# A change to a kernel

A Trainium2 kernel in raw Bass. Each change is traced through the code before it is run; then its result is given, and at the end why.

## The inputs

From the reference program:

~~~python
D_MODEL = 1024
BATCH = 1
SEQ = 256
DEPTH = 1
HEAD_DIM = 64
SWA_HEADS = 8
SWA_KV_HEADS = 2
SWA_WINDOW = 128
SWA_BLOCK = 128
RNN_WIDTH = D_MODEL
RNN_BLOCKS = 16
RNN_BLOCK_WIDTH = RNN_WIDTH // RNN_BLOCKS
RNN_CONV = 4
RGLRU_C = 8.0
MOBA_HEADS = 8
MOBA_BLOCK = 256
MOBA_TOPK = 3
NUM_BUCKETS = 32
MAX_DISTANCE = 2048
D_FF = 2816
FFN_CONV = 3
RMS_EPS = 1e-6
NEG_INF = -1e30
N_BRANCH = 3
SWA_Q = SWA_HEADS * HEAD_DIM
SWA_KV = SWA_KV_HEADS * HEAD_DIM
MOBA_W = MOBA_HEADS * HEAD_DIM
IN_WIDTHS = (SWA_Q, SWA_KV, SWA_KV, RNN_WIDTH, RNN_WIDTH, MOBA_W, MOBA_W, MOBA_W, N_BRANCH * D_MODEL)
IN_OFFSETS = tuple(sum(IN_WIDTHS[:i + 1]) for i in range(len(IN_WIDTHS) - 1))
D_IN = sum(IN_WIDTHS)
D_MIX = SWA_Q + RNN_WIDTH + MOBA_W
DEPTH_2 = 2
MEM_LEN = 256
CONV_D = D_MODEL
CONV_K = 31
N_HEADS = 8
V_DIM = 2 * HEAD_DIM
QK_D = N_HEADS * 2 * HEAD_DIM
ATTN_D = N_HEADS * V_DIM
Q_BLOCK = 128
N_BUCKETS = 32
MAX_DISTANCE_2 = 128
POOL_WINDOWS = (2, 4, 8, 16)
X_HEADS = 4
def setup_inputs(seed=0):
    out = dict(first_inputs(seed))
    for name, value in second_inputs(seed + 1).items():
        if name != "x":
            out[name + "_2"] = value
    return out
def setup_inputs(seed=0):
    import zlib
    import numpy as np
    out = dict(_drawn_inputs(seed))
    spreads = {}
    factors = {'norm_mix': 5.022,
     'norm_ffn': 2.702,
     'qnorm_a': 8.0,
     'knorm_a': 8.0,
     'sinks': 8.0,
     'rnn_conv_b': 7.56,
     'rnn_gate_a_b': 8.0,
     'rnn_gate_x_b': 8.0,
     'qnorm_c': 8.0,
     'knorm_c': 8.0,
     'ffn_conv_b': 6.599,
     'conv_dw_b_2': 2.894,
     'conv_ln_b_2': 6.385,
     'attn_lam_2': 5.036}
    for name, (base, spread) in spreads.items():
        noise = np.random.default_rng([zlib.crc32(name.encode()), seed]).standard_normal(out[name].shape)
        drawn = base * np.exp(spread * noise) if base else spread * noise
        out[name] = __import__('jax').numpy.asarray(drawn.astype(out[name].dtype))
    for name, factor in factors.items():
        out[name] = (out[name] * factor).astype(out[name].dtype)
    return out
~~~

## The kernel

This version passes the check below. Parts that the changes do not touch are left out, as marked.

~~~python
import math
from contextlib import ExitStack
import concourse.bass as bass
from concourse import mybir
F32 = mybir.dt.float32
F32R = mybir.dt.float32r
ALU = mybir.AluOpType
ACT = mybir.ActivationFunctionType
AX_X = mybir.AxisListType.X
P = 128
T = 256
TT = T // P
D = 1024
NF = D // P
# ... lines 15 to 20 stand in the diff
CONV_K = 31
RNN_K = 4
FFN_K = 3
LAYERS = 2
UNIT_KT = 4
COLS = 256
RAW = 6
# ... lines 28 to 32 left out
W_IN_1 = dict(qa=(0, 512), ka=(512, 128), va=(640, 128), xr=(768, 1024), yr=(1792, 1024), qc=(2816, 512),
# ... lines 34 to 36 left out
ROW_TILES = []
# ... lines 38 to 40 left out
        at = 0
# ... lines 42 to 60 left out
def plan(stop=None):
# ... lines 62 to 69 left out
    def add(kind, **k):
        S.append((kind, k))
    def gemm(w, col, kts, x, evac, ft0=0, form="F", cols=COLS, side=(), src=None, **k):
# ... lines 73 to 76 left out
        for j in range(n):
            nk = min(per, kts - j * per)
# ... lines 79 to 92 left out
        for kind, k in S:
# ... lines 94 to 96 left out
        for kind, k in S:
# ... lines 98 to 100 left out
        for kind, k in S:
# ... lines 102 to 109 left out
    def split(buf, gen, src, fts=NF, ft0=0, **k):
# ... lines 111 to 158 left out
        if cfg in ("swa", "moba"):
# ... lines 160 to 181 left out
        pending.append(dict(key=key, form=form, v=xv[0], **k))
# ... lines 183 to 202 left out
        first, second, sums = mod_vector(n, initial, 2 * n)
        first_mods += [first, on_pe.pop(0), second] + behind
        behind = [sums]
    first_mods += on_pe + behind + [("mod_sum", dict(first=0, count=2 * NF, s=initial))]
    S += first_mods[:8]
    add("params", part=0)
# ... lines 209 to 214 stand in the diff
    x_stats("b1x")
    add("adapt", key="b1h", rstd="b1x", shift=0, scale=1, norm="norm_mix", after=None, v=0)
    def z1(name, j, evac, form="F", cols=COLS, **k):
        gemm("w_in", W_IN_1[name][0] + j * COLS, NF, ("H", "b1h"), evac, form=form, cols=cols, **k)
    waiting, normed = [], []
    def qk_units(name, n, dst, gain):
        for j in range(n):
            s = new_stat()
            normed.append(s)
            b = len(normed) % 2
            k = dict(dst=dst, ft=2 * j, b=b, before=normed[-3] if len(normed) > 2 else None)
# ... lines 226 to 231 left out
            waiting.append(dict(dst=dst, ft=2 * j, gain=gain, s=s, b=b))
# ... lines 233 to 280 left out
    def mod_slots(chunks):
        slots, behind = [], []
        for n in chunks:
            s = new_stat()
            first, second, sums = mod_vector(n, s, 0)
            slots += [[first], [second] + behind]
            behind = [sums, ("mod_sum", dict(first=2 * n, count=2, s=s))]
        return slots + [behind]
    add("hankel", which=0, l=0, after=None)
    xy, swa_in, moba_in = collect(inputs_xy), collect(inputs_swa), collect(inputs_moba)
    moba_in = spread(moba_in, attention("swa", 4))
    moba_in.append(("hankel", dict(which=1, l=0, after=("scores", "swa", 3))))
    xr_units = 1 + max(i for i, (kind, _) in enumerate(xy) if kind == "evac_xr")
    S += xy[:xr_units]
    def oa_part():
        split("G", "oa", "qa", fts=4)
        merge_ab()
    oa = collect(oa_part)
    moba = attention("moba", 4)
    first = len(moba) * 3 // 7
    rest = xy[xr_units:] + swa_in + moba_in + spread(oa, moba[:first])
    rest = spread(rest, rnn_slots())
    rest += spread(collect(merge_b), moba[first:])
# ... lines 304 to 307 left out
    begin = [i for i, (kind, _) in enumerate(rest) if kind == "unit"][20]
# ... lines 309 to 355 left out
    def mixer(l):
# ... lines 357 to 371 left out
        def queries_pool():
            after = readers.get("G")
# ... lines 374 to 432 left out
    def cross(l):
# ... lines 434 to 443 left out
        heads = attention(f"cross{l}", 4)
# ... lines 445 to 475 left out
def build(nc, a, out, scratch, marks, final, stop=None):
    steps, splits, raws, stat_before = plan(stop)
    ctx = ExitStack()
    sb = lambda name, shape, dt=F32: ctx.enter_context(nc.sbuf_tensor(name, shape, dt))
    RAWB = sb("raw_weights", [P, RAW, UNIT_KT, COLS])
    WH, WL = sb("weights_hi", [P, SPLIT, UNIT_KT, COLS], F32R), sb("weights_lo", [P, SPLIT, UNIT_KT, COLS], F32R)
    X, Y = sb("x_res", [P, NF, T]), sb("y", [P, NF, T])
    SQ = sb("squares", [P, NF, T])
    RX, RY, RQ = sb("rstd_x", [P, T]), sb("rstd_y", [P, T]), sb("rstd_q", [P, 2, T])
    RT = sb("rstd_tok", [P, TT])
    ASQ = sb("small_squares", [P, 2, 2, T])
    CT = sb("param_cols", [P, NCOLS])
    HALFB = sb("half_gate_bias", [P, 2 * NF])
    MODC = sb("mod_cols", [P, 48])
    ACC = sb("mod_partial", [P, 2, COLS])
    CC, SP4, QG = sb("silu_c", [P, NF]), sb("softplus4", [P, NF]), sb("qk_gains", [P, 4])
    ONES, IDENT, FLIP, HEADS = (sb(n, [P, P]) for n in ("ones", "ident", "flip", "headsum"))
    EPS = sb("eps", [P, 4])
    LAM, SINK = sb("neg_lam", [P, LAYERS]), sb("neg_sinks", [P, 8])
    NM, DEN, RD, ES = sb("neg_max", [P, 4]), sb("den", [P, 4]), sb("rden", [P, 4]), sb("sink_exp", [P, 4])
    HH, HL = sb("h_hi", [P, NF, T], F32R), sb("h_lo", [P, NF, T], F32R)
    def overlay(**shapes):
        with ExitStack() as c:
            return {n: c.enter_context(nc.sbuf_tensor(n, *(s if isinstance(s, tuple) else (s,)), F32)
                                       if not isinstance(s, tuple) else nc.sbuf_tensor(n, s[0], s[1]))
                    for n, s in shapes.items()}
    R = F32R
    o_set = overlay(rows=[P, len(ROW_TILES), P], xtok=[P, TT, D], onehot=[33, 3, LINE], relb=[33, 24],
                    lines=[8, 3, LINE], lamb=[P, LAYERS * 4 * HD], lamp=[P, LAYERS * 2, HD], lams=[P, LAYERS * 2],
# ... lines 505 to 522 left out
    RT8 = sb("adapt_gain", [P, NF])
    MGS = {"b1": SQ[:], "m": o_m["pu"][:]}
    last_x = max([k["v"] for kind, k in steps if kind == "residual"], default=0)
    n_pairs = 1 + max([k["id"] for kind, k in steps if kind.startswith("evac")], default=-1)
    last_pairs = [p for p in (n_pairs - 2, n_pairs - 1) if p >= 0]
    GP = ctx.enter_context(nc.psum_tensor("gemm_ps", [P, 2, 2, 512], F32))
    PB = ctx.enter_context(nc.psum_tensor("misc_ps", [P, 4, 512], F32))
    GPF = GP[:].rearrange("p a b c -> p (a b c)")
    PBF = PB[:].rearrange("p a b -> p (a b)")
    STAT = PB[:, 3, :]
# ... lines 533 to 539 stand in the diff
        "pe_setup", "pool_setup"]
    sems = {n: ctx.enter_context(nc.semaphore(n)) for n in names}
    count = {}
    def up(name, reached=None, by=1):
        count[name] = count.get(name, 0) + by
        if reached is not None:
            marks[reached] = (name, count[name])
        return count[name]
    def mark(reached, name):
        marks[reached] = (name, count[name])
    def at(*reached):
        assert reached in marks or not final, reached
        return marks.get(reached, (None, 1))[1]
# ... lines 553 to 563 left out
    BUF = {"x": X, "y": Y, "qa": o_b1["qa"], "ka": o_b1["ka"], "qc": o_b1["qc"], "kc": o_b1["kc"], "va": o_b1["va"],
# ... lines 565 to 578 left out
    def att(cfg, i):
        if cfg in ("swa", "moba"):
# ... lines 581 to 583 left out
            return dict(maps=2, q=[q[64 * m:64 * m + 64, i, :] for m in (0, 1)],
                        k=[k[64 * m:64 * m + 64, kt, :] for m in (0, 1)],
                        v=[[v[:, b, vcol(m):vcol(m) + HD] for b in (0, 1)] for m in (0, 1)],
                        hank=o_b1["hank1"], head=[2 * i, 2 * i + 1], E=o_b1["e1"][:, i % 2], PT=o_b1["pt1"], o=q[:, i, :],
                        causal=True, pack="pair", hname=("hank", 0 if cfg == "swa" else 1, 0))
        l = int(cfg[-1])
        if cfg[:4] == "diff":
            q, k, v = o_m["q"], o_m["k"], o_m["v"]
            return dict(maps=2, q=[q[64 * m:64 * m + 64, i, :] for m in (0, 1)],
                        k=[k[64 * m:64 * m + 64, i, :] for m in (0, 1)],
                        v=[[v[:, b, i * P:(i + 1) * P] for b in (0, 1)]], hank=o_m["hank2"], head=[i, i],
                        E=o_m["e2"], PT=o_m["pt2"], o=q[:, i, :], causal=True, pack="diff", hname=("hank", 2, l))
        q, k, v = o_c["xq"], o_c["xk"], o_c["xv"]
        return dict(maps=1, q=[[q[:, 2 * i + f, :] for f in (0, 1)]], k=[[k[:, 2 * i + f, :] for f in (0, 1)]],
                    v=[[v[:, b, (2 * i + f) * P:(2 * i + f + 1) * P] for b in (0, 1)] for f in (0, 1)],
                    hank=None, E=o_c["e3"], PT=o_c["pt3"], o=q[:, 2 * i:2 * i + 2, :], causal=False, pack="cross",
                    hname=None)
    def scores_at(c, qt, m, nk):
        return PB[:, qt, 0:nk] if c["maps"] == 1 else PB[:, m, P * qt:P * qt + nk]
# ... lines 603 to 606 left out
    def ready_of(k):
        src, f, gen = k["src"], k["f"], k["gen"]
# ... lines 609 to 627 left out
    def _(sp):
        c_cols = bass.AP(tensor=a["c"].tensor, offset=a["c"].offset, ap=[[1, P], [P, NF]])
        sp.dma_start(o_set["c_cols"][:], c_cols, allow_slow_non_contiguous=True).then_inc(sems["c_in"], 16)
        up("c_in", ("c_in",), by=16)
        src = {"norm_mix": a["norm_mix"], "norm_ffn": a["norm_ffn"], "b_mod": a["b_mod"],
# ... lines 633 to 640 left out
        def load_rows(tiles, sem, mark):
            for i in tiles:
                for name, at_, n in ROW_TILES[i][1]:
                    if name == "qk_gain":
                        for j, g in enumerate(("qnorm_a", "knorm_a", "qnorm_c", "knorm_c")):
                            for h in range(2):
                                sp.dma_start(o_set["rows"][at_ + j:at_ + j + 1, i, h * HD:(h + 1) * HD], a[g]).then_inc(sems["rows_in2"], 16)
                                up("rows_in2", by=16)
                        continue
                    ap = src[name]
                    first = used.get(name, 0)
                    used[name] = first + n
                    flat = bass.AP(tensor=ap.tensor, offset=ap.offset + first * P, ap=[[P, n], [1, P]])
                    sp.dma_start(o_set["rows"][at_:at_ + n, i, :], flat).then_inc(sems[sem], 16)
                    up(sem, mark, by=16)
        for u in raws:
            r = u["raw"]
            if r == RAW:
                sp.dma_start(IDENT[:], a["ident"]).then_inc(sems["ident_in"], 16)
                up("ident_in", ("ident",), by=16)
                load_rows((0,), "rows_in", ("rows",))
                sp.dma_start(o_set["xtok"][:], a["x"][0].rearrange("(t p) d -> p t d", p=P)).then_inc(sems["x_in"], 16)
                up("x_in", ("xtok",), by=16)
                sp.dma_start(FLIP[:], a["flip"]).then_inc(sems["consts_in"], 16)
                up("consts_in", by=16)
                sp.dma_start(HEADS[:], a["headsum"]).then_inc(sems["consts_in"], 16)
                up("consts_in", ("consts",), by=16)
            if r == 2 * NF + 3:
                load_rows(range(1, len(ROW_TILES)), "rows_in2", ("rows2",))
            if r >= RAW:
                sp.wait_ge(*done(("free", r - RAW)))
            w = W_DRAM[u["w"]](u).rearrange("(k p) n -> p k n", p=P)
            if u["src"] == "mod":
                sp.dma_start(mod_raw(r), w[:, :, u["col"]:u["col"] + P]).then_inc(sems[f"raw_landed{r % RAW}"], 16)
                up(f"raw_landed{r % RAW}", ("landed", r), by=16)
                continue
            w = w[:, u["kt0"]:u["kt0"] + u["nkt"], :]
            dst = RAWB[:, r % RAW, 0:u["nkt"], :] if u["src"] == "dup" else unit_of(RAWB, r % RAW, u)
            sem = f"raw_landed{r % RAW}"
            if u["src"] == "dup":
                for g in range(4):
                    c = u["col"] + (g // 2) * HD
                    sp.dma_start(dst[:, :, g * HD:(g + 1) * HD], w[:, :, c:c + HD]).then_inc(sems[sem], 16)
                    up(sem, ("landed", r), by=16)
            else:
                sp.dma_start(dst, w[:, :, u["col"]:u["col"] + u["cols"]]).then_inc(sems[sem], 16)
                up(sem, ("landed", r), by=16)
        sp.wait_ge(sems["act_setup"], at("otok"))
        sp.dma_start(out[0].rearrange("(t p) d -> p t d", p=P), o_o["otok"][:]).then_inc(sems["y_out"], 16)
        sp.wait_ge(sems["y_out"], up("y_out", by=16))
    @block.tensor
    def _(pe):
        state = dict(att=None, scores=None)
# ... lines 694 to 696 left out
        def pe_unit(u):
# ... lines 698 to 705 left out
            ps = GP[:, u["pair"] % 2, :, :]
# ... lines 707 to 723 left out
        def pe_window(k):
            ps, u, g = STAT.rearrange("p (a t) -> p a t", a=2), BUF["pt"], k["g"]
            stat_free(k["s"])
            pe.wait_ge(*done(("tm", "pt", k["l"], g * COLS)))
            pe.wait_ge(sems["windows_in"], at("win", k["l"]))
# ... lines 729 to 736 left out
                pe.wait_ge(sems["ident_in"], at("ident"))
                pe.wait_ge(sems["rows_in"], at("rows"))
# ... lines 739 to 747 left out
            pe.wait_ge(sems["x_in"], at("xtok"))
# ... lines 749 to 775 left out
        def pe_bias(k):
            pe.wait_ge(sems["bias_in"], at("bias_in"))
# ... lines 778 to 784 left out
        def pe_stat(k):
            squares = o_c["msq"] if k["key"].endswith("cm") else SQ
            stat_free(k["s"])
            pe.wait_ge(sems["vec_setup"], at("ones"))
# ... lines 789 to 801 left out
        def pe_rstd_cols(k):
            stat_free(k["s"])
            src = o_c["rm"] if k["key"].endswith("cm") else RX
            pe.wait_ge(sems["act_norm"], at("rstd", k["key"]))
            for t in range(TT):
                mm = pe.transpose(STAT[:, t * P:(t + 1) * P], src[:, t * P:(t + 1) * P], IDENT[:])
            mm.then_inc(sems["pe_norm"], 1)
            up("pe_norm", ("rt_ps", k["s"]))
        def pe_qk_norm(k):
            stat_free(k["s"])
            pe.wait_ge(sems["act_drain"], at("asq", k["dst"], k["ft"]))
            pe.wait_ge(sems["consts_in"], at("consts"))
            mm = pe.matmul(STAT[:, :], HEADS[:], ASQ[:, k["b"]].rearrange("p a t -> p (a t)"), start=True, stop=True)
            mm.then_inc(sems["pe_norm"], 1)
            up("pe_norm", ("stat", k["s"]))
# ... lines 817 to 828 stand in the diff
            elif k["cfg"][:4] == "diff":
                pe.wait_ge(sems["vec_drain"], at("fm", "q", int(k["cfg"][-1]), k["i"] // 2 * 2))
            else:
                pe.wait_ge(sems["vec_drain"], at("fm", "xq", int(k["cfg"][-1]), 2 * k["i"]))
                pe.wait_ge(sems["vec_drain"], at("fm", "xk", int(k["cfg"][-1]), 6))
            for qt in range(2):
                nk = P * (qt + 1) if c["causal"] else T
                for m in range(c["maps"]):
                    ps = scores_at(c, qt, m, nk)
                    if c["pack"] == "cross":
                        for f in (0, 1):
# ... lines 840 to 847 stand in the diff
            c, m = att(k["cfg"], k["i"]), k["m"]
            pe.wait_ge(sems["vec_attn"], at("probs", k["cfg"], k["i"]))
            if m:
                pe.wait_ge(sems["act_attn"], at("pt", k["cfg"], k["i"], 0))
            elif state["att"] is not None:
                pe.wait_ge(sems["vec_attn"], at("o_raw", *state["att"]))
                if state["att"][0][:4] == "diff":
                    pe.wait_ge(sems["act_attn"], at("o_sq", *state["att"]))
            for kb in (0, 1):
                for qt in ((0, 1) if kb == 0 or c["pack"] == "cross" else (1,)):
                    at_ = qt * P if kb == 0 else 2 * P + (qt * P if c["pack"] == "cross" else 0)
                    mm = pe.transpose(TURN[:, at_:at_ + P], c["E"][:, qt, m, kb * P:(kb + 1) * P], IDENT[:])
            mm.then_inc(sems["pe_attn"], 1)
            up("pe_attn", ("turned", k["cfg"], k["i"], m))
        def pe_pv(k):
            c = att(k["cfg"], k["i"])
            pe.wait_ge(sems["act_attn"], at("pt", k["cfg"], k["i"], 1 if c["pack"] == "pair" else 0))
            if c["pack"] == "cross":
                pe.wait_ge(*done(("tm", "xv", int(k["cfg"][-1]), k["i"] * COLS)))
            elif k["cfg"][:4] != "diff":
                pe.wait_ge(*done(("tm", {"swa": "va", "moba": "vc"}[k["cfg"]], 0)))
            PT = c["PT"]
# ... lines 870 to 879 left out
            mm.then_inc(sems["pe_attn"], 1)
            up("pe_attn", ("o_ps", k["cfg"], k["i"]))
            state["att"] = (k["cfg"], k["i"])
        def pe_subln(k):
            stat_free(k["s"])
            pe.wait_ge(sems["act_attn"], at("o_sq", k["cfg"], k["i"]))
            mm = pe.matmul(STAT[:, :], ONES[:], ASQ[:, k["i"] // 2 % 2].rearrange("p a t -> p (a t)"), start=True,
                           stop=True)
            mm.then_inc(sems["pe_attn"], 1)
            up("pe_attn", ("stat", k["s"]))
        def pe_rnn_gate(k):
            stat_free(k["s"])
            pe.wait_ge(sems["vec_rnn"], at("xc", k["f"]))
            pe.wait_ge(sems["blocks_in"], at("blocks"))
            pe.wait_ge(sems["pool_setup"], at("bd_zero"))
# ... lines 895 to 914 left out
            pe.wait_ge(sems["mem_in"], at("memt", k["l"]))
            if state["att"] is not None:
                pe.wait_ge(sems["vec_attn"], at("o_raw", *state["att"]))
                if state["att"][0][:4] == "diff":
                    pe.wait_ge(sems["act_attn"], at("o_sq", *state["att"]))
# ... lines 920 to 938 left out
        parts = dict(unit=pe_unit, window=pe_window, params=pe_params, turn_x=pe_turn_x, mod=pe_mod, mod_col=pe_mod_col, bias=pe_bias, stat=pe_stat, ystat=pe_ystat,
# ... lines 940 to 942 left out
        for kind, k in steps:
# ... lines 944 to 946 left out
    def _(act):
        state = dict(rq=None)
# ... lines 949 to 987 left out
                act.copy(o_set["lines"][:, i, :], PB[0:8, i, 0:LINE]).then_inc(sems["act_setup"], 1)
# ... lines 989 to 1003 left out
        def act_adapt(k):
            for f in range(NF):
                act.wait_ge(sems["vec_norm"], at("adapted", k["key"], f))
                if k["after"] is not None:
                    act.wait_ge(sems["gemm_done"], at("unit", k["after"]))
                act.activation(HH[:, f, :], Y[:, f, :], ACT.Identity, bias=MODC[:, 8 * k["shift"] + f:8 * k["shift"] + f + 1]).then_inc(sems["act_split"], 1)
                up("act_split", ("split_hi", "H", k["key"], f))
        def act_split(k):
# ... lines 1012 to 1014 left out
            if k["after"] is not None:
                act.wait_ge(sems["gemm_done"], at("unit", k["after"]))
            src = source(k)
            c = k.get("col")
            scale = 0.5 if k.get("half") else 1.0
            act.activation(h[:, k["ft0"] + f, :], src, ACT.Copy, scale=col(c[0], c[1] + f) if c else scale).then_inc(sems["act_split"], 1)
# ... lines 1021 to 1036 left out
        def act_evac_qk(k):
# ... lines 1038 to 1043 left out
            mark(("asq", k["dst"], k["ft"]), "act_drain")
        def act_qk_norm(k):
            act.wait_ge(sems["pe_norm"], at("stat", k["s"]))
            if state["rq"] is not None:
                act.wait_ge(*done(state["rq"]))
            rstd(RQ[:].rearrange("p a t -> p (a t)"), STAT[:, :], 1.0 / HD, 0, "act_norm", ("rstd_q", k["s"]), k["s"])
            state["rq"] = ("rq_read", k["s"])
        def act_evac_v1(k):
            act.wait_ge(sems["gemm_done"], at("unit", k["last_unit"]))
            act.copy(BUF[k["dst"]][:, :, k["c0"]:k["c0"] + k["cols"]], GP[:, k["id"] % 2, :, 0:k["cols"]]).then_inc(sems["act_drain"], 1)
            up("act_drain", ("evac", k["id"]))
            mark(("tm", k["dst"], 0), "act_drain")
        def act_softmax(k):
            c = att(k["cfg"], k["i"])
            act.wait_ge(sems["vec_attn"], at("max", k["cfg"], k["i"]))
            for qt in range(2):
# ... lines 1060 to 1066 stand in the diff
                up("act_attn", ("sink_exp", k["cfg"], k["i"]))
        def act_turn(k):
            c, m = att(k["cfg"], k["i"]), k["m"]
            act.wait_ge(sems["pe_attn"], at("turned", k["cfg"], k["i"], m))
            n = 512 if c["pack"] == "cross" else 384
            act.copy(c["PT"][:, m * n:(m + 1) * n], TURN[:, 0:n]).then_inc(sems["act_attn"], 1)
            up("act_attn", ("pt", k["cfg"], k["i"], m))
        def act_pv(k):
            if k["cfg"][:4] == "diff":
                act.wait_ge(sems["pe_attn"], at("o_ps", k["cfg"], k["i"]))
                act.activation(ASQ[:, k["i"] // 2 % 2, k["i"] % 2, :], PV[:, 0:T], ACT.Square).then_inc(sems["act_attn"], 1)
                up("act_attn", ("o_sq", k["cfg"], k["i"]))
        def act_subln(k):
            act.wait_ge(sems["pe_attn"], at("stat", k["s"]))
            if state["rq"] is not None:
                act.wait_ge(*done(state["rq"]))
            rstd(RQ[:].rearrange("p a t -> p (a t)"), STAT[:, :], 1.0 / (2 * HD), 0, "act_attn", ("rstd_q", k["s"]), k["s"])
            state["rq"] = ("rq_read", k["s"])
        def act_evac_xr(k):
            act.wait_ge(sems["gemm_done"], at("unit", k["last_unit"]))
            act.wait_ge(sems["vec_rnn"], at("pads1"))
# ... lines 1088 to 1102 left out
        def act_rnn_gate(k):
# ... lines 1104 to 1108 left out
            for g in range(2):
                act.activation(o_b1["rg"][:, f % 2, g, :], STAT[:, g * T:(g + 1) * T], ACT.Tanh, scale=0.5,
                               bias=HALFB[:, 8 * g + f:8 * g + f + 1]).then_inc(sems["act_rnn"], 1)
                up("act_rnn", ("stat_read", k["s"]))
            mark(("gate_tanh", "rnn", f), "act_rnn")
        def act_rnn_in(k):
# ... lines 1115 to 1117 left out
            act.activation(o_b1["xr"][:, f, 0:T], s, ACT.Exp, scale=-1.0).then_inc(sems["act_rnn"], 1)
# ... lines 1119 to 1149 left out
        def act_up1(k):
# ... lines 1151 to 1157 left out
            act.copy(o_f1["up"][:, v, :, FFN_K - 1:], slot(k["id"])).then_inc(sems["act_drain"], 1)
# ... lines 1159 to 1161 left out
            for i in range(2):
                f = 22 * v + 2 * j + i
                act.activation(o_f1["uc"][:, j % 2, v, i, :], slot(k["id"])[:, i, :], ACT.Identity,
                               scale=col("ffn_conv_w", 44 * (FFN_K - 1) + f),
                               bias=col("ffn_conv_b", f)).then_inc(sems["act_drain"], 1)
                up("act_drain", ("evac", k["id"]))
        def act_hid_split(k):
            h = xbuf("HID", k["gen"])[0]
            src = o_f1["hf1"] if k["gen"] == "b1u" else o_f2["hf"]
# ... lines 1171 to 1215 left out
        parts = dict(setup=act_setup, params=act_params, bias=act_bias, log_exp=act_log_exp, square=act_square, rstd=act_rstd, adapt=act_adapt,
# ... lines 1217 to 1220 left out
                     hid_split=act_hid_split, conv31=act_conv31, cln_mean=act_cln_mean, cln_var=act_cln_var,
                     cln_out=act_cln_out, window=act_window, evac_pool_w=act_evac_pool_w, finish=act_finish)
        for kind, k in steps:
# ... lines 1224 to 1230 left out
    def _(dve):
# ... lines 1232 to 1255 left out
            dve.wait_ge(sems["small_in"], at("small"))
# ... lines 1257 to 1314 left out
            if u["by"] == "tensor":
# ... lines 1316 to 1343 left out
            dve.wait_ge(sems["line_out"], at("lines_out"))
# ... lines 1345 to 1352 left out
        def vec_split(k):
            h, l_ = xbuf(k["buf"], k["gen"])
            f, d = k["f"], k["ft0"] + k["f"]
            src = source(k)
# ... lines 1357 to 1393 left out
        def vec_evac_qk(k):
            dve.wait_ge(sems["act_drain"], at("asq", k["dst"], k["ft"]))
            dve.tensor_copy(BUF[k["dst"]][:, k["ft"]:k["ft"] + 2, :], slot(k["id"])).then_inc(sems["vec_drain"], 1)
            up("vec_drain", ("evac", k["id"]))
            mark(("qk_raw", k["dst"], k["ft"]), "vec_drain")
        def vec_qk_norm(k):
            d = BUF[k["dst"]][:, k["ft"]:k["ft"] + 2, :]
            dve.wait_ge(sems["act_norm"], at("rstd_q", k["s"]))
            dve.wait_ge(sems["vec_drain"], at("qk_raw", k["dst"], k["ft"]))
# ... lines 1403 to 1405 left out
        def vec_scaled(k):
            dve.wait_ge(sems["gemm_done"], at("unit", k["last_unit"]))
            dve.wait_ge(sems["act_norm"], at("rstd", k["x"][1]))
            dve.scalar_tensor_tensor(out=BUF[k["dst"]][:, k["ft"]:k["ft"] + 2, :], in0=slot(k["id"]), scalar=k["by"], in1=bc((o_c["rm"] if k["x"][0] == "M" else RX)[:]), op0=ALU.mult, op1=ALU.mult).then_inc(sems["vec_drain"], 1)
            up("vec_drain", ("evac", k["id"]))
            mark(("fm", k["dst"], k["l"], k["ft"]), "vec_drain")
        def vec_v2(k):
            dve.wait_ge(sems["gemm_done"], at("unit", k["last_unit"]))
            for t in range(TT):
                dve.tensor_scalar(BUF[k["dst"]][:, t, k["c0"]:k["c0"] + k["cols"]], GP[:, k["id"] % 2, t, 0:k["cols"]], RT[:, t:t + 1], None, ALU.mult).then_inc(sems["vec_drain"], 1)
                up("vec_drain", ("evac", k["id"]))
            mark(("tm", k["dst"], k["l"]), "vec_drain")
            for c in range(k["c0"], k["c0"] + k["cols"], COLS):
                mark(("tm", k["dst"], k["l"], c), "vec_drain")
        def vec_softmax(k):
# ... lines 1421 to 1429 stand in the diff
                i = k["i"]
                dve.wait_ge(sems["vec_attn"], at("max", k["cfg"], k["i"]))
                for qt in range(2):
                    j = slice(2 * qt, 2 * qt + 2)
                    dve.tensor_tensor(NM[:, j], NM[:, j], SINK[:, 2 * i:2 * i + 2], ALU.min).then_inc(sems["vec_attn"], 1)
                    last_min = up("vec_attn")
                dve.wait_ge(sems["vec_attn"], last_min)
                for qt in range(2):
                    j = slice(2 * qt, 2 * qt + 2)
                    dve.tensor_tensor(ES[:, j], NM[:, j], SINK[:, 2 * i:2 * i + 2], ALU.subtract).then_inc(sems["vec_attn"], 1)
                    up("vec_attn", ("max", k["cfg"], k["i"]))
                dve.wait_ge(sems["act_attn"], at("sink_exp", k["cfg"], k["i"]))
            dve.wait_ge(sems["act_attn"], at("exps", k["cfg"], k["i"]))
            js = slice(0, 4) if M == 2 else slice(0, 3, 2)
            if sink:
                dve.tensor_tensor(DEN[:], DEN[:], ES[:], ALU.add).then_inc(sems["vec_attn"], 1)
                dve.wait_ge(sems["vec_attn"], up("vec_attn"))
            dve.reciprocal(RD[:, js], DEN[:, js]).then_inc(sems["vec_attn"], 1)
            dve.wait_ge(sems["vec_attn"], up("vec_attn"))
            E = c["E"]
            if c["pack"] == "diff":
                l = int(k["cfg"][-1])
                dve.tensor_scalar(RD[:, 1:4:2], RD[:, 1:4:2], LAM[:, l:l + 1], None, ALU.mult).then_inc(sems["vec_attn"], 1)
                dve.wait_ge(sems["vec_attn"], up("vec_attn"))
                second = []
                for qt in range(2):
                    nk = P * (qt + 1)
                    dve.tensor_scalar(E[:, qt, 1, 0:nk], E[:, qt, 1, 0:nk], RD[:, 2 * qt + 1:2 * qt + 2], None, ALU.mult).then_inc(sems["vec_attn"], 1)
                    second.append(up("vec_attn"))
                for qt in range(2):
                    nk = P * (qt + 1)
                    dve.wait_ge(sems["vec_attn"], second[qt])
                    dve.scalar_tensor_tensor(out=E[:, qt, 0, 0:nk], in0=E[:, qt, 0, 0:nk], scalar=RD[:, 2 * qt:2 * qt + 1], in1=E[:, qt, 1, 0:nk], op0=ALU.mult, op1=ALU.add).then_inc(sems["vec_attn"], 1)
                    up("vec_attn", ("probs", k["cfg"], k["i"]))
            else:
                for qt in range(2):
                    nk = P * (qt + 1) if c["causal"] else T
                    for m in range(M):
                        j = 2 * qt + m
                        dve.tensor_scalar(E[:, qt, m, 0:nk], E[:, qt, m, 0:nk], RD[:, j:j + 1], None, ALU.mult).then_inc(sems["vec_attn"], 1)
                        up("vec_attn", ("probs", k["cfg"], k["i"]))
        def vec_pv(k):
            c = att(k["cfg"], k["i"])
            dve.wait_ge(sems["pe_attn"], at("o_ps", k["cfg"], k["i"]))
            if c["pack"] == "diff":
                dve.wait_ge(sems["act_attn"], at("o_sq", k["cfg"], k["i"]))
            src = PV[:, 0:T] if c["pack"] != "cross" else PV.rearrange("p (f t) -> p f t", f=2)
            dve.tensor_copy(c["o"], src).then_inc(sems["vec_attn"], 1)
# ... lines 1478 to 1480 left out
        def vec_subln(k):
            o = o_m["q"][:, k["i"] - 1:k["i"] + 1, :]
            dve.wait_ge(sems["act_attn"], at("rstd_q", k["s"]))
            dve.wait_ge(sems["vec_attn"], at("o_raw", k["cfg"], k["i"]))
            dve.scalar_tensor_tensor(out=o, in0=o, scalar=col("subln" + k["cfg"][-1]), in1=RQ[:], op0=ALU.mult,
                                     op1=ALU.mult).then_inc(sems["vec_attn"], 1)
# ... lines 1487 to 1494 left out
            dve.memset(o_f1["up"][:, :, :, 0:FFN_K - 1], 0.0).then_inc(sems["vec_ffn"], 1)
# ... lines 1496 to 1685 left out
        parts = dict(setup=vec_setup, params=vec_params, turn_x=vec_turn_x, mod=vec_mod, mod_sum=vec_mod_sum, adapt=vec_adapt, split=vec_split,
                     scaled_y=vec_scaled_y, residual=vec_residual, rstd_cols=vec_rstd_cols, evac_qk=vec_evac_qk, qk_norm=vec_qk_norm,
                     evac_scaled=vec_scaled, evac_v2=vec_v2, softmax=vec_softmax, pv=vec_pv, subln=vec_subln,
                     pads1=vec_pads1, pads_f1=vec_pads_f1, rnn_conv=vec_rnn_conv, rnn_in=vec_rnn_in, rnn_mult=vec_rnn_mult, evac_yr=vec_evac_yr, gelu=vec_gelu, conv31=vec_conv31, rnn_scan=vec_rnn_scan,
# ... lines 1690 to 1693 left out
        for kind, k in steps:
# ... lines 1695 to 1701 left out
    def _(pool):
        def pool_setup(k):
            pool.dma_start(o_set["sinks_in"][:], bass.AP(tensor=a["sinks"].tensor, offset=0, ap=[[0, P], [1, 8]])).then_inc(sems["small_in"], 16)
            up("small_in", by=16)
            pool.dma_start(o_set["lamb"][:], bass.AP(tensor=a["attn_lam_2"].tensor, offset=0, ap=[[0, P], [1, LAYERS * 4 * HD]])).then_inc(sems["small_in"], 16)
            up("small_in", ("small",), by=16)
            pool.dma_start(o_set["onehot"][:], a["onehot"]).then_inc(sems["bias_in"], 16)
            up("bias_in", by=16)
            pool.dma_start(o_set["relb"][0:32, 0:16], a["rel_bias"]).then_inc(sems["bias_in"], 16)
            up("bias_in", by=16)
            pool.dma_start(o_set["relb"][0:32, 16:24], a["rel_bias_2"]).then_inc(sems["bias_in"], 16)
# ... lines 1713 to 1727 stand in the diff
                pool.dma_start(o_m["win"][:], a["windows"]).then_inc(sems["windows_in"], 16)
                up("windows_in", ("win", k["l"]), by=16)
        def pool_blocks(k):
            pool.wait_ge(sems["line_out"], at("lines_out"))
            pool.wait_ge(sems["vec_setup"], at("setup_end"))
            pool.memset(o_b1["bd"][:], 0.0).then_inc(sems["pool_setup"], 1)
            pool.wait_ge(sems["pool_setup"], up("pool_setup", ("bd_zero",)))
            for g, n in enumerate(("rnn_gate_a_w", "rnn_gate_x_w")):
                w = a[n][0].rearrange("(f two) k n -> two k f n", two=2)
                for h in range(2):
                    pool.dma_start(o_b1["bd"][h * HD:(h + 1) * HD, :, g, h * HD:(h + 1) * HD], w[h]).then_inc(sems["blocks_in"], 16)
                    up("blocks_in", ("blocks",), by=16)
        def pool_hid_split(k):
            h, l_ = xbuf("HID", k["gen"])
            src = (o_f1["hf1"] if k["gen"] == "b1u" else o_f2["hf"])[:, k["j"] % 2]
            s = slice(2 * k["j"], 2 * k["j"] + 2)
            pool.wait_ge(sems["act_ffn"], at("hid_hi", k["gen"], k["j"]))
            pool.tensor_tensor(l_[:, s, :], src, h[:, s, :], ALU.subtract).then_inc(sems["hidden_rest"], 1)
            up("hidden_rest", ("split", "HID", k["gen"], 2 * k["j"]))
            mark(("split", "HID", k["gen"], 2 * k["j"] + 1), "hidden_rest")
        def pool_mem_load(k):
# ... lines 1749 to 1755 stand in the diff
    ctx.close()
OUT_SHAPE = (1, T, D)
def shape_constants():
    import numpy as np
    def one_hot(max_distance, masked):
        d = 255 - np.arange(LINE)
        dist = np.maximum(d, 0)
        ratio = np.log(np.maximum(dist, 1).astype(np.float32) / np.float32(16)) / np.float32(math.log(max_distance / 16))
        large = np.minimum(16 + (ratio * np.float32(16)).astype(np.int32), 31)
        bucket = np.where(dist < 16, dist, large)
        o = np.zeros((33, LINE), np.float32)
        o[bucket, np.arange(LINE)] = 1.0
        o[32] = np.where(masked(d), NEG, 0.0)
        return o
    onehot = np.stack([one_hot(2048, lambda d: (d < 0) | (d >= 128)), one_hot(2048, lambda d: d < 0),
                       one_hot(128, lambda d: d < 0)], axis=1)
    heads = np.zeros((P, P), np.float32)
    heads[:HD, :HD] = heads[HD:, HD:] = 1.0
    t = np.arange(T)
    windows = []
    for w in (2, 4, 8, 16):
        behind = t[None, :] - t[:, None]
        share = (1.0 / np.minimum(t + 1, w)).astype(np.float32)
        m = np.where((behind >= 0) & (behind < w), share[None, :], np.float32(0.0)) - np.eye(T, dtype=np.float32)
        windows.append(np.concatenate([m[:P], m[P:, P:]], axis=1))
    windows = np.ascontiguousarray(np.stack(windows, axis=1).astype(np.float32))
    return {"ident": np.eye(P, dtype=np.float32), "flip": np.ascontiguousarray(np.eye(P, dtype=np.float32)[::-1]),
            "headsum": heads, "onehot": np.ascontiguousarray(onehot), "windows": windows}
def declare(nc, arrays):
# ... lines 1785 to 1791 stand in the diff
    from concourse.bass_utils import run_bass_kernel_spmd
    arrays = {n: np.ascontiguousarray(v) for n, v in inputs.items()} | shape_constants()
    marks = {}
    for final in (False, True):
        nc = bacc.Bacc("TRN2", target_bir_lowering=False, num_devices=1)
        build(nc, *declare(nc, arrays), marks, final)
    r = run_bass_kernel_spmd(nc, [{f"in_{n}_dram": v for n, v in arrays.items()}], core_ids=[0])
    return r.results[0]["out_0_dram"]
~~~

## The check

Each version is built for the chip and then run in the instruction-level simulator with its race detector on. The run must end, and the outputs must be finite and agree with the reference within bounds. A version can fail by a data race, a semaphore race, a deadlock, NaN or inf, wrong values, a read of memory that it has not written, or a refusal by the build. The simulator fills memory that was never written with NaN and refuses most reads of bytes that still belong to an earlier tile. The race detector takes semaphore waits and drains, with what follows from them, as order. Queue order serves between TensorE's matmuls and transposes, except in the row-tile case below; on another engine it does not order a compute instruction's write after an earlier compute instruction's read, whatever the distance. It also counts as data races, when nothing orders them, two engines on one PSUM bank and 32-partition quadrant, reads included; two matmuls from different row tiles of one tiling mode into one bank and quadrant; and two Pool instructions in which different Q7 cores both read or both write the same 16 partitions, the cores being counted from each operand's start partition. A wait on an engine's compute instruction covers its earlier compute instructions. Most reads of SBUF or PSUM bytes last written under another tensor's name are refused, padding included.

## Change 1, to the kernel above

~~~diff
--- before.py
+++ after.py
@@ -15,6 +15,7 @@
 DFF = 2816
 HD = 64
 LINE = 384
+ROWS = P * (LINE + 1)
 RMS_EPS = 1e-6
 LN_EPS = 1e-5
 RGLRU_C = 8.0
@@ -209,6 +210,8 @@
     add("turn_x")
     S += first_mods[8:16]
     add("bias")
+    for i in range(3):
+        add("bias_rows", which=i)
     S += first_mods[16:]
     for m in range(AHEAD):
         add("presplit", m=m)
@@ -533,7 +536,7 @@
     TURN = PB[:, 2, :]
     PV = PB[:, 2, :]
     names = [f"raw_landed{i}" for i in range(RAW)] + [
-        "consts_in", "ident_in", "x_in", "bias_in", "small_in", "windows_in", "hankel_in", "line_out", "mem_in", "rows_in", "blocks_in", "y_out",
+        "consts_in", "ident_in", "x_in", "bias_in", "small_in", "windows_in", "hankel_in", "line_out", "bias_rows", "mem_in", "rows_in", "blocks_in", "y_out",
         "weights_rounded", "weights_rest", "gemm_done", "act_drain", "vec_drain", "act_norm", "vec_norm", "pe_norm",
         "act_attn", "vec_attn", "pe_attn", "act_rnn", "vec_rnn", "pe_rnn", "act_ffn", "vec_ffn", "act_split",
         "vec_split", "act_conv", "vec_conv", "hidden_rest", "vec_mod", "c_in", "rows_in2", "act_gelu", "vec_gelu", "pe_mod", "act_setup", "vec_setup",
@@ -817,12 +820,13 @@
         def pe_scores(k):
             c = att(k["cfg"], k["i"])
             if state["scores"] is not None:
-                pe.wait_ge(sems["act_attn"], at("exps", *state["scores"]))
+                if state["scores"][0][:5] == "cross":
+                    pe.wait_ge(sems["act_attn"], at("exps", *state["scores"]))
+                else:
+                    pe.wait_ge(sems["vec_attn"], at("biased", *state["scores"]))
             else:
                 pe.wait_ge(sems["act_setup"], at("lines_read"))
             state["scores"] = (k["cfg"], k["i"])
-            if c["hname"] is not None:
-                pe.wait_ge(sems["hankel_in"], at(*c["hname"]))
             if k["cfg"] in ("swa", "moba"):
                 pe.wait_ge(sems["vec_norm"], at("qk", "qa" if k["cfg"] == "swa" else "qc", k["i"] // 2 * 2))
                 pe.wait_ge(sems["vec_norm"], at("qk", "ka", 0))
@@ -840,8 +844,7 @@
                             mm = pe.matmul(ps, c["q"][0][f][:, qt * P:(qt + 1) * P], c["k"][0][f], start=f == 0,
                                            stop=f == 1)
                     else:
-                        pe.matmul(ps, c["q"][m][:, qt * P:(qt + 1) * P], c["k"][m][:, 0:nk], start=True, stop=False)
-                        mm = pe.matmul(ps, FLIP[:], c["hank"][:, c["head"][m], T - nk:T], start=False, stop=True)
+                        mm = pe.matmul(ps, c["q"][m][:, qt * P:(qt + 1) * P], c["k"][m][:, 0:nk], start=True, stop=True)
             mm.then_inc(sems["pe_attn"], 1)
             up("pe_attn", ("scores", k["cfg"], k["i"]))
         def pe_turn(k):
@@ -1060,7 +1063,8 @@
                 nk = P * (qt + 1) if c["causal"] else T
                 for m in range(c["maps"]):
                     j = 2 * qt + m
-                    act.activation(c["E"][:, qt, m, 0:nk], scores_at(c, qt, m, nk), ACT.Exp, bias=NM[:, j:j + 1], accum_out=DEN[:, j:j + 1]).then_inc(sems["act_attn"], 1)
+                    logits = scores_at(c, qt, m, nk) if c["maps"] == 1 else c["E"][:, qt, m, 0:nk]
+                    act.activation(c["E"][:, qt, m, 0:nk], logits, ACT.Exp, bias=NM[:, j:j + 1], accum_out=DEN[:, j:j + 1]).then_inc(sems["act_attn"], 1)
                     up("act_attn", ("exps", k["cfg"], k["i"]))
             if k["cfg"] == "swa":
                 act.activation(ES[:], ES[:], ACT.Exp).then_inc(sems["act_attn"], 1)
@@ -1421,9 +1425,28 @@
             V, c = "vec_attn", att(k["cfg"], k["i"])
             M = c["maps"]
             dve.wait_ge(sems["pe_attn"], at("scores", k["cfg"], k["i"]))
+            if M == 2:
+                dve.wait_ge(sems["hankel_in"], at(*c["hname"]))
+                if c["pack"] == "diff":
+                    if k["i"]:
+                        dve.wait_ge(sems["pe_attn"], at("turned", k["cfg"], k["i"] - 1, 0))
+                elif k["i"] >= 2:
+                    dve.wait_ge(sems["pe_attn"], at("turned", k["cfg"], k["i"] - 2, 1))
+                elif k["cfg"] == "moba":
+                    dve.wait_ge(sems["pe_attn"], at("turned", "swa", k["i"] + 2, 1))
+                biased = []
+                for qt in range(2):
+                    nk = P * (qt + 1)
+                    rows = c["hank"][:, c["head"][0]:c["head"][0] + (1 if c["pack"] == "diff" else 2), T - nk:T]
+                    if c["pack"] == "diff":
+                        rows = rows.to_broadcast([P, 2, nk])
+                    dve.tensor_tensor(c["E"][:, qt, :, 0:nk], PB[:, 0:2, P * qt:P * qt + nk], rows, ALU.add).then_inc(sems["vec_attn"], 1)
+                    biased.append(up("vec_attn", ("biased", k["cfg"], k["i"])))
             for qt in range(2):
                 nk = P * (qt + 1) if c["causal"] else T
-                dve.tensor_reduce(NM[:, 2 * qt:2 * qt + M], PB[:, 0:2, P * qt:P * qt + nk] if M == 2 else PB[:, qt, 0:nk], AX_X, ALU.max, negate=True).then_inc(sems["vec_attn"], 1)
+                if M == 2:
+                    dve.wait_ge(sems["vec_attn"], biased[qt])
+                dve.tensor_reduce(NM[:, 2 * qt:2 * qt + M], c["E"][:, qt, :, 0:nk] if M == 2 else PB[:, qt, 0:nk], AX_X, ALU.max, negate=True).then_inc(sems["vec_attn"], 1)
                 up("vec_attn", ("max", k["cfg"], k["i"]))
             sink = k["cfg"] == "swa"
             if sink:
@@ -1713,15 +1736,23 @@
             up("bias_in", ("bias_in",), by=16)
         def pool_bias(k):
             pool.wait_ge(sems["act_setup"], at("lines_read"))
-            pool.dma_start(scratch.rearrange("i h j -> h i j"), o_set["lines"][:]).then_inc(sems["line_out"], 16)
+            lines = bass.AP(tensor=scratch.tensor, offset=0, ap=[[LINE, 8], [8 * LINE, 3], [1, LINE]])
+            pool.dma_start(lines, o_set["lines"][:]).then_inc(sems["line_out"], 16)
             up("line_out", ("lines_out",), by=16)
+        def pool_bias_rows(k):
+            i = k["which"]
+            pool.wait_ge(sems["line_out"], at("lines_out"))
+            src = bass.AP(tensor=scratch.tensor, offset=i * 8 * LINE, ap=[[LINE, 8], [0, P], [1, LINE]])
+            dst = bass.AP(tensor=scratch.tensor, offset=3 * 8 * LINE + i * 8 * ROWS, ap=[[ROWS, 8], [LINE + 1, P], [1, LINE]])
+            pool.dma_start(dst, src).then_inc(sems["bias_rows"], 16)
+            up("bias_rows", ("bias_rows", i), by=16)
         def pool_hankel(k):
-            pool.wait_ge(sems["line_out"], at("lines_out"))
+            pool.wait_ge(sems["bias_rows"], at("bias_rows", k["which"]))
             pool.wait_ge(sems["vec_setup"], at("setup_end"))
             if k["after"] is not None:
                 pool.wait_ge(*done(k["after"]))
             dst = o_m["hank2"] if k["which"] == 2 else o_b1["hank1"]
-            src = bass.AP(tensor=scratch.tensor, offset=k["which"] * 8 * LINE, ap=[[1, P], [LINE, 8], [1, T]])
+            src = bass.AP(tensor=scratch.tensor, offset=3 * 8 * LINE + k["which"] * 8 * ROWS + P - 1, ap=[[LINE, P], [ROWS, 8], [1, T]])
             pool.dma_start(dst[:], src).then_inc(sems["hankel_in"], 16)
             up("hankel_in", ("hank", k["which"], k["l"]), by=16)
             if k["which"] == 2:
@@ -1749,7 +1780,7 @@
             pool.wait_ge(sems["vec_split"], at(*k["after"]))
             pool.dma_start(o_c["memt"][:], a["mem_2"][0].rearrange("(t p) d -> p t d", p=P)).then_inc(sems["mem_in"], 16)
             up("mem_in", ("memt", k["l"]), by=16)
-        parts = dict(setup=pool_setup, bias=pool_bias, hankel=pool_hankel, mem_load=pool_mem_load, hid_split=pool_hid_split, pads1=pool_blocks)
+        parts = dict(setup=pool_setup, bias=pool_bias, bias_rows=pool_bias_rows, hankel=pool_hankel, mem_load=pool_mem_load, hid_split=pool_hid_split, pads1=pool_blocks)
         for kind, k in steps:
             if kind in parts:
                 parts[kind](k)
@@ -1785,7 +1816,7 @@
     aps = {n: nc.dram_tensor(f"in_{n}_dram", v.shape, mybir.dt.from_np(v.dtype), kind="ExternalInput").ap()
            for n, v in arrays.items()}
     out = nc.dram_tensor("out_0_dram", OUT_SHAPE, F32, kind="ExternalOutput").ap()
-    return aps, out, nc.dram_tensor("bias_lines", (3, 8, LINE), F32, kind="Internal").ap()
+    return aps, out, nc.dram_tensor("bias_lines", (3 * 8 * (LINE + ROWS),), F32, kind="Internal").ap()
 def kernel(**inputs):
     import numpy as np
     import concourse.bacc as bacc
~~~

### Trace

1. The hunks in order.
 - `ROWS = P * (LINE + 1)` = 128 × 385 = 49280.
 - The plan adds three `bias_rows` steps (which 0, 1, 2) after `bias`.
 - One new semaphore, `bias_rows`.
 - `pe_scores`: waits for `biased` instead of `exps` unless the previous attention is cross; loses its `hankel_in` wait and the `FLIP` matmul; the score matmul gets `stop=True`.
 - `act_softmax`: Exp reads `E` in place when maps is 2.
 - `vec_softmax`: waits for `hankel_in` and an earlier `turned`, adds PSUM banks 0 and 1 to `hank` into `E`, and reduces from `E`.
 - Pool: flat scratch, new `pool_bias_rows`, new source and wait in `pool_hankel`.
 - `parts` and the scratch size, 24 × (384 + 49280) elements.

2. Do the new DRAM indices give the same bias? The line write puts `lines[h, i, j]` at h·384 + i·3072 + j, the former layout. The expansion writes line[j] at 385·r + j for r = 0..127, j = 0..383, leaving a hole at j = 384. The reader takes 127 + 384·p + t. Row r = p leaves j = 127 − p + t: p = 0 gives 127..382, p = 64 gives 63..318, p = 127 gives 0..255. The hole is never read. Formerly `FLIP` selected row 127 − p of a Hankel view, line[127 − p + t]. The values agree. The last byte touched lies within the allocation: base 9216 + 24·49280 is its exact end. Destination rows step 385 for 384 elements, so no element is written twice; the zero step is in the source, which may repeat.

3. Is the new add legal? One input is PSUM `PB[:, 0:2, ...]`, the other SBUF `hank`, the output SBUF `E`. The Trainium skill's PSUM page permits one PSUM tensor input on VectorE. For qt = 0 the shape is [P, 2, 128]; for qt = 1, [P, 2, 256] from column 128, ending at 384 of 512. For swa, head 2i selects two rows; diff broadcasts its single row over two maps. The reduce waits for `biased[qt]`, so its same-engine read is ordered.

4. Can the next scores overwrite banks 0 and 1 too early? PE waits for the last `biased` mark of the preceding non-cross attention, after both PSUM reads. For cross it still waits for `exps`. ACT no longer reads these banks when maps is 2. This closes the bank conflict.

5. Does DVE overwrite `E` while PE still transposes it? For swa and moba `E` alternates by i % 2. At i = 2 the wait is for `turned` of i = 0, m = 1, the later map. At moba i = 0 and 1 it is swa 2 and 3. Diff waits for i − 1. Exp and probability writes follow on that chain. NM is also safe: the DVE softmax for i waited for `exps` of i before returning, so its next NM write comes after the ACT read, although PE no longer enforces that.

6. What does each `bias_rows` wait prove? `pool_bias_rows` waits for `line_out` once and issues
 `pool.dma_start(dst, src).then_inc(sems["bias_rows"], 16)`.
 Three such steps follow each other with no wait on `bias_rows` between them. Marks: which 0 → 16, which 1 → 32, which 2 → 48. Each DMA runs on up to 16 engines that finish independently.

7. `pool_hankel` for which = 0 executes `pool.wait_ge(sems["bias_rows"], at("bias_rows", 0))`, that is ≥ 16, while the DMAs for which 1 and 2 may be in flight. Their increments go to the same counter. The Trainium skill's DMA page says that two in-flight DMAs sharing one semaphore can let a wait pass before the earlier DMA has landed, and that intermediate counts do not identify the bytes. It also says DMAs through one engine are not completion-ordered. Ten increments from DMA 0 and six from DMA 1 satisfy 16; so may 16 from DMA 1 alone.

8. Does another line close this? `setup_end` on `vec_setup` does not wait for `bias_rows` in any printed line, and `line_out` covers only the source lines. The other multi-DMA semaphores printed, such as `bias_in` and `blocks_in`, are waited on at their final totals, while `raw_landed` is split by slot with a `free` wait before reuse. Here 16 and 32 are partial totals of 48. The wait for 48 is sound, the one for 16 is not. The suspicion stands: different increments can meet the wait, and the read of the row region for which 0 is then unordered with its writer.

9. Does the reload of `hank1` still follow its last reader? The plan keeps `("hankel", dict(which=1, l=0, after=("scores", "swa", 3)))`. That mark is on `pe_attn`. Formerly the last reader was the PE `FLIP` matmul, covered by it. Now the reader is the DVE add for swa 3, which itself starts only after `scores` of swa 3 and reads heads 6 and 7 of `hank1`. Pool's DMA rewrites the whole of `hank1` after the same mark. Nothing printed makes Pool wait for `biased` of swa 3. This is a second fault, a data race on SBUF. The earlier adds are ordered, because PE scores for swa 3 waited for `biased` of swa 2.

10. Could removing PE's `hankel_in` wait leave two hankel DMAs overlapping on that semaphore? Scores of swa 3 follow `biased` of swa 2, which follows the DVE wait for hankel 0. Hankel 1 is therefore issued after hankel 0 landed. That count is sound. The `after` conditions for which 2 are in left-out lines.

11. Ranking. Index arithmetic, operands, banks and `E` reuse hold. Two faults remain: the shared `bias_rows` counter with waits at partial totals, met at the first hankel load before any attention; and the unordered reload of `hank1` after swa scores 3, met later. Both are missing orders in the program. The semaphore fault is reached first, so the forecast is a semaphore race, with a data race as the alternative should the detector treat same-queue DMA increments as ordered.

Verdict before the run: it fails with a semaphore race (chance of passing: 4 in 100).

### Result

The version failed with a semaphore race.

~~~text
SemaphoreRace: Pool (I-32893) waits for semaphore $114 bias_rows >= 16, which can be met by Pool (I-32887) (incremented it to 16) and also by Pool (I-32891) (incremented it to 48): on hardware the wait may pass after either.
~~~

## Trying a fix

Steps 6 to 8 found it. `$114 bias_rows >= 16` is the which 0 wait in `pool_hankel`; I-32887 is the first expansion, reaching 16, and I-32891 the third, reaching 48. Waiting for the final total counts all three. The patch also mends step 9's early `hank1` reload.

~~~diff
--- before.py
+++ after.py
@@ -293,5 +293,5 @@
     xy, swa_in, moba_in = collect(inputs_xy), collect(inputs_swa), collect(inputs_moba)
     moba_in = spread(moba_in, attention("swa", 4))
-    moba_in.append(("hankel", dict(which=1, l=0, after=("scores", "swa", 3))))
+    moba_in.append(("hankel", dict(which=1, l=0, after=("biased", "swa", 3))))
     xr_units = 1 + max(i for i, (kind, _) in enumerate(xy) if kind == "evac_xr")
     S += xy[:xr_units]
@@ -1748,5 +1748,5 @@
             up("bias_rows", ("bias_rows", i), by=16)
         def pool_hankel(k):
-            pool.wait_ge(sems["bias_rows"], at("bias_rows", k["which"]))
+            pool.wait_ge(sems["bias_rows"], at("bias_rows", 2))
             pool.wait_ge(sems["vec_setup"], at("setup_end"))
             if k["after"] is not None:
~~~

A wait for 48 needs every increment of all three expansions, so no subset can meet it. The reload of `hank1` now waits for both adds of swa 3, which need only hankel 0, so no cycle appears. No semaphore or memory is added. The remaining risk lies in left-out lines: an `after` for which 2, or a reuse of `hank2` or bank space, that still counts on the former PE or ACT reader. Chance of passing: 77 in 100.

The patched version passed the check.

The pass bears out the wait for 48, which cures the partial-total fault. The load for which 0 gives up its overlap with expansions 1 and 2. The forecast's "which need only hankel 0" holds of the Hankel loads alone: the adds also wait for `scores` of swa 3 and `turned` of swa 1, and in the printed lines neither waits for hankel 1. The risk that it named lies in left-out lines, and the check met no fault there. The `hank1` hunk was not tested alone, and the patched version was not run on a chip.

## Why change 1 failed

The deciding rule stands in the message and in the Trainium skill's DMA page: DMAs in flight on one semaphore do not show by an intermediate count whose bytes landed, and issue order does not order completion. Before the change one line write raised `line_out`, and its full count was awaited.

For `hank1` the rule is that an overwrite must follow the last reader. Formerly that was the `FLIP` matmul, covered by the `scores` mark.

By that page a chip could meet the fault too: the Hankel load may read DRAM rows not yet written and give wrong biases. The failing version was not run on a chip.

The trace in hindsight. The forecast was right. Steps 6 and 7 decided it.

Step 8 is false in "The other multi-DMA semaphores printed ... are waited on at their final totals": `hankel_in` is waited at 16 for which = 0, though which = 1 raises it to 32. Step 10's chain makes that wait safe.

The result settles step 11's doubt whether DMA increments from one queue count as ordered: they do not.

Step 9's second fault, the reload of `hank1` after `("scores", "swa", 3)`, rests partly on `done`, which is left out. It was not reported and was not run separately. The patched version lacks it, since the reload waits for `("biased", "swa", 3)`.

To carry over. When a change issues several DMAs on one semaphore with no wait between them, check that every wait uses the total of all of them, or give each DMA its own semaphore. While the DMAs that it counts may be in flight, a wait at a partial total is sound only where each increment that it does not count is ordered after the wait or after the increments that it counts. When a buffer's last reader moves to another engine, check that its reload is ordered after the new reader, by that reader's mark or by one that follows it.
